# A change to a kernel

A Trainium2 kernel in raw Bass. Each change is traced through the code before it is run; then its result is given, and at the end why.

## The inputs

From the reference program:

~~~python
D_MODEL = 1024
BATCH = 1
SEQ = 256
DEPTH = 1
MEM_LEN = 256
HEAD_DIM = 128
ATTN_HEADS = 6
ATTN_KV_HEADS = 2
ATTN_GROUP = ATTN_HEADS // ATTN_KV_HEADS
WINDOW = 128
BLOCK = 128
ROPE_DIM = HEAD_DIM // 4
ROPE_THETA = 500000.0
LRU_WIDTH = 768
LRU_BLOCKS = 6
LRU_BLOCK_W = LRU_WIDTH // LRU_BLOCKS
CONV_WIDTH = 4
CONV_LEFT = CONV_WIDTH // 2
LRU_C = 8.0
MEM_HEADS = 4
N_BRANCH = 3
PEER_HEADS = 8
PEER_KEYS = 128
PEER_EXPERTS = PEER_KEYS * PEER_KEYS
PEER_QDIM = 256
PEER_HALF = PEER_QDIM // 2
PEER_TOPK = 16
PEER_CHUNK = 128
EPS = 1e-6
NEG_INF = -1e30
ATTN_Q_W = ATTN_HEADS * HEAD_DIM
ATTN_KV_W = ATTN_KV_HEADS * HEAD_DIM
MEM_Q_W = MEM_HEADS * HEAD_DIM
GATE_W = N_BRANCH * D_MODEL
IN_W = ATTN_Q_W + 2 * ATTN_KV_W + 2 * LRU_WIDTH + MEM_Q_W + GATE_W
DEPTH_2 = 2
N_MIXERS = 2
D_FF = 4 * D_MODEL
RMS_EPS = 1e-6
NEG_INF_2 = -1e30
GDN_HEADS = D_MODEL // 128
GDN_DK = 128
GDN_DV = 128
GDN_CONV = 5
GDN_CHUNK = 64
GDN_QKV = GDN_HEADS * (2 * GDN_DK + GDN_DV)
def setup_inputs(seed=0):
    out = dict(first_inputs(seed))
    for name, value in second_inputs(seed + 1).items():
        if name != "x":
            out[name + "_2"] = value
    return out
def setup_inputs(seed=0):
    import zlib
    import numpy as np
    out = dict(_drawn_inputs(seed))
    spreads = {}
    factors = {'g_mix': 2.789,
     'g_mem': 7.456,
     'gate_b': 6.191,
     'attn_sink': 64.0,
     'lru_br': 8.0,
     'lru_bi': 6.516,
     'norm_mix_2': 3.122,
     'norm_final_2': 23.495,
     'rel_bias_2': 50.368,
     'gdn_norm_w_2': 16.45,
     'g_ffn': 8.0,
     'norm_mlp_2': 8.0,
     'dswa_w_in_2': 2.858,
     'dswa_w_out_2': 2.842}
    for name, (base, spread) in spreads.items():
        noise = np.random.default_rng([zlib.crc32(name.encode()), seed]).standard_normal(out[name].shape)
        drawn = base * np.exp(spread * noise) if base else spread * noise
        out[name] = __import__('jax').numpy.asarray(drawn.astype(out[name].dtype))
    for name, factor in factors.items():
        out[name] = (out[name] * factor).astype(out[name].dtype)
    return out
~~~

## The kernel

This version passes the check below. Parts that the changes do not touch are left out, as marked.

~~~python
from contextlib import ExitStack
import numpy as np
import concourse.bass as bass
from concourse import mybir
F32 = mybir.dt.float32
I32 = mybir.dt.int32
U32 = mybir.dt.uint32
F32R = mybir.dt.float32r
ALU = mybir.AluOpType
ACT = mybir.ActivationFunctionType
AX = mybir.AxisListType
P = 128
S = 256
TT = S // P
D = 1024
KC = D // P
# ... lines 17 to 21 left out
HEADS, KV_HEADS, MEM_HEADS = 6, 2, 4
GROUP = HEADS // KV_HEADS
SCALE = float(P) ** -0.5
LRU_B = 6
# ... lines 26 to 30 left out
DS_HEADS, DS_E, DS_PER = 18, 64, 6
DS_DIL = (1, 4, 16)
# ... lines 33 to 94 left out
    before = (i[:, None] <= i[None, :]).astype(np.float32)
# ... lines 96 to 114 left out
    def up(self, instruction):
        instruction.then_inc(self.sem, 1)
        self.n += 1
    def settle(self, eng):
        eng.wait_ge(self.sem, self.turn + self.n)
# ... lines 120 to 141 left out
    def take(self, *dims):
        v = carve(self.k, self.at, *dims)
        self.at += int(np.prod(dims))
        return v
# ... lines 146 to 201 left out
    for tt in range(TT):
# ... lines 203 to 213 left out
def split_lo(k, dve, u, turn=0):
    dve.wait_ge(k.hi_ready, turn + (u - k.whole_units + 1))
    dve.tensor_tensor(k.ring_lo[:, u % RING, :], k.ring[:, u % RING, :], plain(k.w_hi[:, u % 2, :]), ALU.subtract).then_inc(k.lo_ready, 1)
# ... lines 217 to 225 left out
    for tt in range(TT):
# ... lines 227 to 270 left out
class Seam:
    def __init__(self, k, gcol, banks):
# ... lines 273 to 278 left out
        self.sums, self.mean, self.inverse = (k.small[:, at + a:at + b] for a, b in ((0, 4), (4, 6), (6, 8)))
# ... lines 280 to 282 left out
    def turn(self, pe, j):
        pe.wait_ge(self.k.x_added, self.at + j + 1)
        for c in range(2):
            for tt in range(TT):
                last = pe.transpose(self.k.ps[self.banks[j]][:, c * S + tt * P:c * S + (tt + 1) * P],
                                    self.k.x[:, tt, (2 * j + c) * P:(2 * j + c + 1) * P], self.k.ident)
        last.then_inc(self.k.x_turned, 1)
    def round_hi(self, act, j):
        act.wait_ge(self.k.x_turned, self.at + j + 1)
        for c in range(2):
            n = 2 * j + c
            last = act.activation(self.hi[:, n, :], self.k.ps[self.banks[j]][:, c * S:(c + 1) * S], ACT.Copy,
                                  scale=self.gcol[:, n:n + 1])
# ... lines 296 to 307 left out
        for tt in range(TT):
# ... lines 309 to 345 left out
class QuerySeam(Seam):
    def __init__(self, k, gcol, banks):
# ... lines 348 to 350 left out
        self.sums, self.mean, self.inverse, self.roots = (
            k.small[:, a:b] for a, b in ((32, 40), (40, 42), (42, 44), (44, 46)))
# ... lines 353 to 355 left out
        for tt in range(TT):
# ... lines 357 to 359 left out
class DoubleSeam(Seam):
    def __init__(self, k, gcol, banks):
# ... lines 362 to 364 left out
        self.x_sums, self.w_sums, self.mean, self.inner, self.both, self.product = (
            k.small[:, 4 * n:4 * n + 4] for n in range(6))
        self.roots, self.spare = k.small[:, 24:28], k.small[:, 28:29]
# ... lines 368 to 379 left out
    def factors(self, dve, own):
# ... lines 381 to 388 left out
        own.up(dve.scalar_tensor_tensor(out=e, in0=self.w_sums[:, 0:2], scalar=1.0 / D, in1=e, op0=ALU.mult,
                                        op1=ALU.add))
# ... lines 391 to 393 left out
        own.up(dve.scalar_tensor_tensor(out=e, in0=self.w_sums[:, 2:4], scalar=1.0 / D, in1=e, op0=ALU.mult,
                                        op1=ALU.add))
# ... lines 396 to 398 left out
        for tt in range(TT):
            last = dve.tensor_scalar(self.one[:, tt, :], self.k.ident, self.roots[:, 2 + tt:3 + tt], None, ALU.mult)
        last.then_inc(self.one_ready, 1)
    def take_root(self, act):
        act.wait_ge(self.factor_ready, 1)
        act.activation(self.roots, self.both, ACT.Sqrt).then_inc(self.root_ready, 1)
    def normed(self, dve):
        for tt in range(TT):
# ... lines 407 to 419 left out
class LastNorm:
    def __init__(self, k):
        self.k = k
        self.w, self.g_rows, self.junk = carve(k, 26624, TT, D), carve(k, 28672, D), carve(k, 30720, TT, 2, D // 2)
        self.sums, self.mean, self.inverse, self.root = (k.small[:, a:a + 4] for a in (0, 4, 8, 12))
        self.scaled = ctx_sem(k, "last_scaled")
# ... lines 426 to 447 left out
    def take_root(self, act, tt):
        act.wait_ge(self.mean_ready, self.steps_at + tt + 1)
        act.activation(self.root[:, tt:tt + 1], self.inverse[:, tt:tt + 1], ACT.Sqrt).then_inc(self.root_ready, 1)
    def scale_left(self, dve, tt):
        dve.wait_ge(self.root_ready, self.steps_at + tt + 1)
        dve.tensor_scalar(self.k.x[:, tt, 0:512], self.w[:, tt, 0:512], self.root[:, tt:tt + 1], None,
                          ALU.mult).then_inc(self.scaled, 1)
    def scale_right(self, act, tt):
        act.wait_ge(self.root_ready, self.steps_at + tt + 1)
        act.activation(self.k.x[:, tt, 512:D], self.w[:, tt, 512:D], ACT.Copy,
                       scale=self.root[:, tt:tt + 1]).then_inc(self.scaled, 1)
    def store(self, sp):
        for tt in range(TT):
            sp.wait_ge(self.scaled, 2 * (tt + 1))
            sp.dma_start(self.k.out[tt * P:(tt + 1) * P, :], self.k.x[:, tt, :]).then_inc(self.k.x_saved, 16)
        sp.wait_ge(self.k.x_saved, 48)
def norm_roots(k, act, src, junk, st):
    for tt in range(TT):
        act.activation(junk[:, tt, :], src[:, tt, :], ACT.Square,
                       accum_out=st[:, tt:tt + 1]).then_inc(k.squares, 1)
    act.wait_ge(k.mean_ready, k.norms + 1)
    act.activation(st[:, 6:8], st[:, 4:6], ACT.Sqrt).then_inc(k.root_ready, 1)
# ... lines 470 to 500 left out
        own.up(dve.scalar_tensor_tensor(out=p, in0=p, scalar=1.0 / c, in1=t2, op0=ALU.add, op1=ALU.mult))
        own.settle(dve)
    own.up(dve.scalar_tensor_tensor(out=p, in0=p, scalar=1.0, in1=t, op0=ALU.add, op1=ALU.mult))
# ... lines 504 to 510 left out
def done_mark(k, pe, sem):
    pe.matmul(k.ps[7][0:1, 511:512], k.ident[:, 0:1], k.ident[:, 0:1], start=True, stop=True).then_inc(sem, 1)
def mixer_layout(k):
    lay = Layout(k, 0)
# ... lines 515 to 536 left out
def projections(k):
    m, ps, U = k.mix, k.ps, FIRST
    acc, rope_ps, turn_ps = [ps[0], ps[1]], ps[5], [ps[2], ps[3], ps[4], ps[6]]
    lay = Layout(k, m.free_f)
# ... lines 541 to 550 left out
    st = [k.small[:, 8 * n:8 * n + 8] for n in range(2)]
# ... lines 552 to 555 left out
    own = k.steps
# ... lines 557 to 569 left out
    with k.nc.Block() as block:
# ... lines 571 to 581 left out
        def _(pe):
# ... lines 583 to 588 left out
            def turn(n):
                if n == 0:
                    pe.wait_ge(consts_here, 16)
                pe.wait_ge(k.scaled, TT * (n + 1))
                for j in range(4):
                    if n >= 1:
                        pe.wait_ge(open_lo, 4 * (n - 1) + j + 1)
                    for i in range(2):
                        for tt in range(TT):
                            last = pe.transpose(turn_ps[j][:, i * S + tt * P:i * S + (tt + 1) * P],
                                                scaled_rows[n][:, tt, (2 * j + i) * P:(2 * j + i + 1) * P], k.ident)
# ... lines 600 to 614 left out
            for name, units, turned, src, _ in parts:
                for n in range(units):
# ... lines 617 to 624 left out
                    elif turned:
                        unit_T_split(k, pe, U[name] + n, *src, bank)
                    else:
                        unit_N_split(k, pe, U[name] + n, src, [bank[:, 0:S], bank[:, S:2 * S]])
# ... lines 629 to 634 left out
        def _(act):
# ... lines 636 to 639 left out
            def roots(n):
                src, here, _, _ = opened[n]
                act.wait_ge(here, 16)
                for tt in range(TT):
                    act.activation(scaled_rows[n][:, tt, :], src[:, tt, :], ACT.Square,
                                   accum_out=st[n][:, tt:tt + 1]).then_inc(k.squares, 1)
                act.wait_ge(k.mean_ready, n + 1)
                act.activation(st[n][:, 6:8], st[n][:, 4:6], ACT.Sqrt).then_inc(k.root_ready, 1)
            def high(n):
# ... lines 649 to 651 left out
                for j in range(4):
                    act.wait_ge(k.turned, 4 * n + j + 1)
                    for i in range(2):
                        last = act.activation(dst[0][:, 2 * j + i, :], turn_ps[j][:, i * S:(i + 1) * S], ACT.Copy,
                                              scale=g[:, 2 * j + i:2 * j + i + 1])
# ... lines 657 to 663 left out
            for name, units, _, _, dst in parts:
                for n in range(units):
# ... lines 666 to 678 left out
                    if use == 9:
                        act.wait_ge(lam_abs, 1)
                        act.activation(soft[1], soft[0], ACT.Exp, scale=-1.0).then_inc(lam_exp, 1)
                    use += 1
        @block.vector
        def _(dve):
            def rows(n):
# ... lines 686 to 690 left out
                for tt in range(TT):
                    dve.tensor_scalar(scaled_rows[n][:, tt, :], opened[n][0][:, tt, :], st[n][:, 6 + tt:7 + tt], None,
                                      ALU.mult).then_inc(k.scaled, 1)
# ... lines 694 to 788 left out
def attention(k):
    m, ps, U = k.mix, k.ps, FIRST
    acc, score, pt, out_ps, lru_ps = [ps[0], ps[1]], [ps[2], ps[3]], ps[4], ps[6], [ps[5], ps[7]]
    lay = Layout(k, m.free)
    ptS = lay.take(2, 2, S)
    th = lay.take(2, 2, LRU_B, S)
    twice, square = lay.take(2, LRU_B, S), lay.take(LRU_B, S)
    over_xl = Layout(k, m.at_xl)
    prob, window = over_xl.take(2, TT, S), over_xl.take(TT, S)
    stat = k.small[:, 16:48]
    HN, NG, NP = HEADS + MEM_HEADS, 12, 2 * LRU_B
    AFTER_ROOT = 7
    names = ("gate_out", "lru_out", "window_here", "scores", "probs", "pt_ready", "pt_out", "pv_ready",
             "pv_out", "maxed", "exped", "lru_mm", "lru_log", "lru_exp", "lru_in", "lru_root")
    (gate_out, lru_out, window_here, scores, probs, pt_ready, pt_out, pv_ready, pv_out, maxed, exped,
     lru_mm, lru_log, lru_exp, lru_in, lru_root) = k.second_sems = [k.nc.alloc_semaphore(name=n) for n in names]
    k.nc.clear_and_free_semaphores(k.first_sems)
    own = k.steps
# ... lines 807 to 814 left out
    def flat2(ap):
        return ap.rearrange("p h s -> p (h s)")
    def pdhs(ap):
        return ap.rearrange("p d h s -> p (d h s)")
    with k.nc.Block() as block:
# ... lines 820 to 825 left out
        def _(pe):
# ... lines 827 to 850 left out
            def score_mm(t):
                if t >= 2:
                    pe.wait_ge(exped, exps_to(t - 2))
                qT = m.qmT[:, t, :] if is_mem(t) else m.qkT[:, t - MEM_HEADS, :]
                kT = m.kmT[:, t, :] if is_mem(t) else m.qkT[:, HEADS + (t - MEM_HEADS) // GROUP, :]
                for tt in range(TT):
                    last = pe.matmul(score[t % 2][:, tt * S:(tt + 1) * S], qT[:, tt * P:(tt + 1) * P], kT,
                                     start=True, stop=True)
                last.then_inc(scores, 1)
            def turn_probs(t):
                pe.wait_ge(probs, t + 1)
                if t >= 1:
                    pe.wait_ge(pt_out, t)
                for kt in range(TT):
                    for tt in range(TT):
                        last = pe.transpose(pt[:, kt * S + tt * P:kt * S + (tt + 1) * P],
                                            prob[:, t % 2, tt, kt * P:(kt + 1) * P], k.ident)
                last.then_inc(pt_ready, 1)
# ... lines 869 to 873 left out
                v = (m.vm if is_mem(t) else m.va)[:, :, g * P:(g + 1) * P]
                for kt in range(TT):
                    last = pe.matmul(out_ps[:, 0:S], v[:, kt, :], ptS[:, t % 2, kt, :],
                                     start=(kt == 0), stop=(kt == TT - 1))
                last.then_inc(pv_ready, 1)
# ... lines 879 to 892 stand in the diff
        @block.scalar
        def _(act):
            def lru_tanh(pair):
                if pair in (7, NP - 1):
                    act.wait_ge(k.unit_done, lru_place(pair // 8) + 1)
# ... lines 898 to 900 left out
                for d in range(2):
                    at = 24 + (2 * g + d) * LRU_B + h
                    act.activation(th[:, g, d, h, :], lru_ps[pair % 2][:, d * S:(d + 1) * S], ACT.Tanh, scale=0.5,
                                   bias=k.half_b[:, at:at + 1]).then_inc(lru_out, 1)
            def gate_tanh(n):
                act.wait_ge(k.unit_done, gate_place(n) + 1)
                for b in range(2):
                    act.activation(k.gatesT[:, 2 * n + b, :], acc[n % 2][:, b * S:(b + 1) * S], ACT.Tanh,
                                   scale=0.5, bias=k.half_b[:, 2 * n + b:2 * n + b + 1]).then_inc(gate_out, 1)
            def exps(t):
# ... lines 911 to 914 left out
                for tt in range(TT):
                    src = score[t % 2][:, tt * S:(tt + 1) * S] if is_mem(t) else prob[:, t % 2, tt, :]
                    act.activation(prob[:, t % 2, tt, :], src, ACT.Exp,
                                   bias=stat[:, o + 2 + tt:o + 3 + tt], scale=SCALE if is_mem(t) else 1.0,
# ... lines 919 to 921 left out
            def turned_out(t):
                act.wait_ge(pt_ready, t + 1)
                if t >= 2:
                    act.wait_ge(pv_ready, t - 1)
                act.activation(ptS[:, t % 2, :, :], halves(pt[:, :]), ACT.Copy).then_inc(pt_out, 1)
# ... lines 927 to 930 left out
            def decay(d):
                act.wait_ge(lru_log, d + 1)
                act.activation(flat2(th[:, 1, d]), flat2(th[:, 0, d]), ACT.Tanh, scale=-1.0).then_inc(lru_exp, 1)
                act.wait_ge(lru_exp, 2 * d + 1)
                act.activation(flat2(th[:, 0, d]), flat2(th[:, 0, d]), ACT.Exp).then_inc(lru_exp, 1)
            for s in range(NG):
# ... lines 937 to 952 stand in the diff
                    turned_out(s - 1)
                for pair in early_pairs(s):
                    lru_tanh(pair)
                if s in (1, 2):
                    split_hi(k, act, gate_unit(k, s + 1))
                if 1 <= s <= HN:
                    weighed_out(s - 1)
                for pair in late_pairs(s):
# ... lines 961 to 969 stand in the diff
                    act.wait_ge(pv_out, HN)
                    act.activation(m.heads_r, k.branchT[:, 0:HEADS, :], ACT.Copy)
            gate_tanh(NG - 1)
        @block.vector
        def _(dve):
# ... lines 975 to 1016 left out
            def rates(h):
                dve.wait_ge(lru_out, 2 * (h + 1))
                for d in range(2):
                    own.up(dve.tensor_scalar(th[:, 0, d, h, :], th[:, 0, d, h, :], 1.0,
                                             k.rate[:, d * LRU_B + h:d * LRU_B + h + 1], ALU.add, ALU.mult))
            def doubled(d):
                own.settle(dve)
                dve.wait_ge(lru_out, 2 * NP)
                dve.scalar_tensor_tensor(out=flat2(twice[:, d]), in0=flat2(th[:, 1, d]), scalar=1.0,
                                         in1=flat2(m.xc), op0=ALU.add, op1=ALU.mult).then_inc(lru_log, 1)
            a, om = th[:, 0], th[:, 1]
            def rest(d):
                dve.wait_ge(lru_exp, 2 * d + 2)
                own.up(dve.tensor_tensor(flat2(square), flat2(a[:, d]), flat2(a[:, d]), ALU.mult))
                own.settle(dve)
# ... lines 1032 to 1041 stand in the diff
                own.up(dve.tensor_tensor_scan(out=twice[:, 1, h, ::-1], data0=a[:, 1, h, ::-1],
                                              data1=om[:, 1, h, ::-1], initial=0.0, op0=ALU.mult, op1=ALU.add))
            for s in range(NG):
                if s < HN:
                    highest(s)
                if s == 0:
# ... lines 1048 to 1053 stand in the diff
                    for h in range(4):
                        rates(h)
                if s == 2:
                    for h in range(4, LRU_B):
                        rates(h)
                if s in (1, 2):
                    split_lo(k, dve, gate_unit(k, s + 1))
                if s == 3:
                    doubled(0)
# ... lines 1063 to 1070 stand in the diff
                if s == 10:
                    own.settle(dve)
                    own.up(dve.tensor_tensor(flat2(twice[:, 0]), flat2(twice[:, 0]), flat2(twice[:, 1]), ALU.add))
                if s == 11:
                    own.settle(dve)
                    own.up(dve.tensor_tensor(flat2(k.branchT[:, 6:12, :]), flat2(twice[:, 0]), flat2(m.gl), ALU.mult))
# ... lines 1077 to 1080 left out
def merge(k, seam):
    ps, U = k.ps, FIRST
    lay = Layout(k, 0)
# ... lines 1084 to 1091 left out
    own = k.steps
# ... lines 1093 to 1097 left out
    F = U["merge"]
# ... lines 1099 to 1248 left out
def peer(k, begin, seam):
    ps, U = k.ps, FIRST
    F, Q = U["peer"], U["peer_q"]
    k.G = carve(k, 0, KEYS, S)
    lay = Layout(k, EARLY_R * 2 * S)
# ... lines 1254 to 1269 left out
    scaled = lay.take(KC, S)
# ... lines 1271 to 1278 left out
    names = ("keys_here", "q_out", "score_mm", "score_out", "dve_prepared", "act_prepared", "half_done", "crossed", "summed",
# ... lines 1280 to 1282 left out
    (keys_here, q_out, score_mm, score_out, dve_prepared, act_prepared, half_done, crossed, summed, chosen_ready, chosen_turned,
     slots_ready, gelu_out, hot_ready, spread_mm, multiplied, spread_out, combined, weighted_round,
     weighted_ready, bank_done, query_scaled) = (ctx_sem(k, n) for n in names)
    own = k.steps
# ... lines 1287 to 1319 left out
    def tensor(pe):
        def score(h):
# ... lines 1322 to 1333 left out
            last.then_inc(score_mm, 1)
        def up(j):
            if j < 2:
                pe.wait_ge(q_out, PEER_H)
            elif j < EARLY_R:
                pe.wait_ge(gelu_out, j - 1)
            if j < EARLY_R:
                unit_T_split(k, pe, split_unit(j), *h_pair, ps[j % 2])
                return
            def free(nb):
                if j == EARLY_R:
                    pe.wait_ge(gelu_out, EARLY_R - 1 + nb)
                else:
                    pe.wait_ge(summed, 2 * (j - 1 - EARLY_R) + nb + 1)
            unit_T_banks(k, pe, split_unit(j), k.hT_hi, h_swapped, ps[0:2], half_done, free)
# ... lines 1349 to 1390 left out
        for h in range(PEER_H):
# ... lines 1392 to 1397 left out
            if h == 1:
                pe.wait_ge(k.scaled, TT * k.norms + 1)
# ... lines 1400 to 1410 left out
        for n in range(3):
            for tt in range(TT):
                o = (n % 2) * S + tt * P
                last = pe.transpose(ps[4 + n // 2][:, o:o + P], chosen[:, n, tt, :], k.ident)
# ... lines 1415 to 1423 left out
    def scalar(act):
# ... lines 1425 to 1429 left out
        act.activation(begin.roots, begin.inverse, ACT.Sqrt).then_inc(k.root_ready, 1)
        act.wait_ge(k.root_ready, k.norms + 1)
        for h in range(PEER_H + 1):
# ... lines 1433 to 1436 left out
            if h >= 1:
                act.wait_ge(score_mm, h)
                for tt in range(TT):
                    last = act.activation(sc[:, h - 1, tt].rearrange("p q k -> p (q k)"),
                                          ps[2 + (h - 1) % 2][:, tt * S:(tt + 1) * S], ACT.Copy,
                                          scale=begin.roots[:, tt:tt + 1])
# ... lines 1443 to 1446 left out
            if h == 2:
                act.wait_ge(query_scaled, 1)
                act.activation(flat(k.hT_hi), flat(scaled), ACT.Copy).then_inc(k.rounded_out, 1)
        def gelu(j):
            if j < EARLY_R:
                act.wait_ge(k.unit_done, F + j + 1)
                act.activation(flat(k.G[:, 2 * j:2 * j + 2, :]), ps[j % 2][:, :], ACT.Gelu_apprx_tanh)\
# ... lines 1454 to 1457 left out
        def copy(g):
            act.wait_ge(multiplied, g + 1)
            c = 2 * present(g)
            act.activation(slots_of(k.G, g * GROUP_T)[:, c:, :],
# ... lines 1462 to 1480 left out
        round_up = lambda d, at: act.activation(weighted_hi[:, d % 2], k.G[:, at, :], ACT.Copy)\
# ... lines 1482 to 1499 left out
        act.activation(seam.spare, k.ident[:, 0:1], ACT.Sqrt)
        def body(d, i):
# ... lines 1502 to 1508 left out
            round_up(d + 1, bass.ds(i * 8 + 2 * (d + 1), 2))
# ... lines 1510 to 1522 left out
    def vector(dve):
# ... lines 1524 to 1536 left out
        def factor():
# ... lines 1538 to 1544 left out
            for tt in range(TT):
                last = dve.tensor_scalar(begin.one[:, tt, :], k.ident, begin.roots[:, tt:tt + 1], None, ALU.mult)
            last.then_inc(k.scaled, 1)
# ... lines 1548 to 1552 left out
        for n in range(KC):
            turned = ps[begin.banks[n // 2]][:, (n % 2) * S:(n % 2 + 1) * S]
            last = dve.scalar_tensor_tensor(out=scaled[:, n, :], in0=turned, scalar=begin.gcol[:, n:n + 1],
                                            in1=begin.spread, op0=ALU.mult, op1=ALU.mult)
        last.then_inc(query_scaled, 1)
        for h in range(PEER_H):
            if h == 1:
                dve.wait_ge(k.rounded_out, k.rounds + 1)
                dve.wait_ge(k.x_saved, 16)
                dve.tensor_tensor(k.x_r[:, :], flat(scaled), plain(flat(k.hT_hi)), ALU.subtract).then_inc(dve_prepared, 1)
# ... lines 1563 to 1582 left out
        for out_f, src in zip(part_f, half + [where]):
            own.up(dve.tensor_copy(out_f, src))
        own.settle(dve)
        by_16, by_4, in_4, in_16, whole = part_f
        own.up(dve.scalar_tensor_tensor(out=half_f[0], in0=by_4, scalar=float(TOPK - NEAR_A), in1=by_16, op0=ALU.subtract,
                                        op1=ALU.max))
        own.up(dve.scalar_tensor_tensor(out=in_16, in0=whole, scalar=float(NEAR_A * TOPK), in1=in_16, op0=ALU.is_lt,
                                        op1=ALU.mult))
# ... lines 1591 to 1639 left out
        def multiply(g):
# ... lines 1641 to 1644 left out
            at = slots_of(k.G, g * GROUP_T)[:, 0:c, :]
            dve.tensor_tensor(at, at, bank[g][:, :].rearrange("p (t n) -> p n t", t=GROUP_T)[:, 0:c, :],
                              ALU.mult).then_inc(multiplied, 1)
        def combine(j, g):
            t = g * GROUP_T
            dve.wait_ge(gelu_out, j + 1)
            act, at = halves(ps[2 + j % 2][:, :]), k.G[:, 2 * j:2 * j + 2, :]
# ... lines 1652 to 1657 left out
        take = lambda d, at: dve.tensor_tensor(weighted_lo[:, d % 2], k.G[:, at, :], plain(weighted_hi[:, d % 2]),
# ... lines 1659 to 1708 left out
def gdn_layout(k):
    g = k.gdn = Kernel()
    lay = Layout(k, 0)
# ... lines 1712 to 1722 left out
    small = [k.gdn_small[:, n] for n in range(7)]
    g.g, g.beta, g.G, g.negG, g.eG, g.kd, g.nbe = small
# ... lines 1725 to 1741 left out
def gdn_project(k, seam):
# ... lines 1743 to 1746 left out
    lay = Layout(k, g.at_A)
# ... lines 1748 to 1753 left out
    th, rate = lay.take(TT, 16), lay.take(16)
# ... lines 1755 to 1764 left out
    g.scaled, g.evacuated, g.first_z_out, g.cleared = inv_used, gdn_raw, first_z_out, zeros_set
# ... lines 1766 to 1768 left out
    own = k.steps
# ... lines 1770 to 1783 left out
    def conv_side(dve, n, j):
        for b in range(2):
            tap = taps[:, 24 * j + 2 * n + b:24 * j + 2 * n + b + 1]
            src, dst = padded[:, n % 2, b, j:j + S], g.qkvT[:, 2 * n + b, :]
# ... lines 1788 to 1810 left out
    def tensor(pe):
# ... lines 1812 to 1850 left out
        for n in range(10):
# ... lines 1852 to 1858 left out
            if n == 7:
                pe.wait_ge(sums_ready, 1)
                pe.transpose(turned_G, g.G.rearrange("p s h -> p (s h)"), k.ident).then_inc(g_turned, 1)
# ... lines 1862 to 1869 left out
    def scalar(act):
# ... lines 1871 to 1881 left out
        for n in range(12):
# ... lines 1883 to 1886 left out
            for b in range(2):
                act.activation(g.qkvT[:, 2 * n + b, :], halves(ps[n % 2][:, :])[:, b, :], ACT.Copy,
                               scale=taps[:, middle + b:middle + b + 1])
# ... lines 1890 to 1895 left out
            if n == 9:
# ... lines 1897 to 1899 left out
                act.activation(inv_r[lower, :], inv[upper, :], ACT.Sqrt).then_inc(inv_root, 1)
                act.activation(inv[lower, :], inv[upper, :], ACT.Sqrt).then_inc(inv_root, 1)
                act.activation(inv_r[upper, :], inv[upper, :], ACT.Sqrt).then_inc(inv_root, 1)
            if 1 <= n <= 10:
                silu(act, n - 1)
            if n == 3:
                act.wait_ge(ab_mm, 2)
                act.activation(th, b_of, ACT.Tanh, scale=0.5).then_inc(ab_act, 1)
            if n == 4:
                act.wait_ge(dt_abs, 1)
                act.activation(soft[1], soft[0], ACT.Exp, scale=-1.0).then_inc(dt_exp, 1)
            if n == 8:
                act.wait_ge(sums_ready, 3)
                act.activation(g.eG, g.G, ACT.Exp).then_inc(sums_exp, 1)
                act.activation(g.kd, g.kd, ACT.Exp)
                act.wait_ge(g_turned, 1)
                for s in range(4):
                    last = act.activation(g.row_parts[0][0:SYS, s, :], turned_G, ACT.Copy,
                                          scale=g.rows_of[:, s:s + 1])
# ... lines 1919 to 1922 left out
    def vector(dve):
# ... lines 1924 to 1952 left out
        def scale(n):
# ... lines 1954 to 1972 left out
        def sums_out():
            dve.wait_ge(sums_mm, 1)
            total4 = g.total.rearrange("p (s h) -> p s h", s=4)
            dve.tensor_copy(g.G, SUMS[:, 0:32].rearrange("p (s h) -> p s h", s=4)).then_inc(sums_ready, 1)
# ... lines 1977 to 1979 left out
            dve.tensor_scalar(g.negG, g.G, -1.0, None, ALU.mult).then_inc(sums_ready, 1)
            dve.tensor_tensor(g.kd, total4, g.G, ALU.subtract).then_inc(sums_ready, 1)
# ... lines 1982 to 2019 left out
def gdn_solve(k, seam):
# ... lines 2021 to 2033 left out
    lay = Layout(k, g.at_A)
    v1, state = lay.take(2 * H, P), lay.take(2 * H, P)
    rhs, v2 = g.kq.rearrange("p h (d n) -> p (h d) n", d=2), carve(k, g.at_v, 2 * H, P)
    lay = Layout(k, g.at_kdec + 2 * H * S)
# ... lines 2038 to 2051 left out
    own = k.steps
# ... lines 2053 to 2076 left out
    def tensor(pe):
        def keys(h):
            pe.wait_ge(g.scaled, min(6 + h, H))
# ... lines 2080 to 2096 left out
        def natural(h):
            if h >= 2:
                pe.wait_ge(natural_out, h - 1)
            for n, src in enumerate((g.kT, g.vT)):
                for tt in range(TT):
                    last = pe.transpose(NAT[h % 2][:, (2 * n + tt) * P:(2 * n + tt + 1) * P],
                                        src[:, h, tt * P:(tt + 1) * P], k.ident)
            last.then_inc(natural_mm, 1)
        k.whole_units += WHOLE_Z
        for h in range(H):
            if h == 0:
                pe.wait_ge(g.evacuated, H + H // 2)
            elif h == 1:
# ... lines 2110 to 2228 left out
        def read_out(q):
# ... lines 2230 to 2232 left out
            pe.matmul(ps[4 + q][:, :], k.ident, group(from_state, q), start=True, stop=False)
# ... lines 2234 to 2243 left out
        def turn(q):
            pe.wait_ge(o_scaled, q + 1)
            for c in range(4):
                last = pe.transpose(ps[q][:, c * P:(c + 1) * P], o[:, 4 * q + c, :], k.ident)
            last.then_inc(o_turned, 1)
        out_bank = lambda n, tt: ps[(4 + 2 * n + tt) % 8][:, 0:S]
        def out_of(n, tt, parts, heads, final=(2, H - 1)):
# ... lines 2251 to 2281 left out
    def scalar(act):
        for h in range(H):
# ... lines 2284 to 2286 left out
            for s in range(2):
                act.activation(g.dA[:, h % 2, s, :], RA[h % 2][:, s * P:(s + 1) * P], ACT.Exp, scale=-1.0,
                               bias=g.G[:, s, h:h + 1])
            for s in range(4):
                last = act.activation(g.intraT[:, h, s, :], RI[h % 2][:, s * P:(s + 1) * P], ACT.Exp,
                                      bias=g.negG[:, s, h:h + 1])
# ... lines 2293 to 2299 left out
        def natural(h):
            act.wait_ge(natural_mm, h + 1)
            nat = NAT[h % 2]
            for tt in range(TT):
                act.activation(g.kdec[:, h, tt, :], nat[:, tt * P:(tt + 1) * P], ACT.Copy,
                               scale=g.kd[:, 3 * tt, h:h + 1])
            for t in range(2):
                act.activation(g.bv[:, h, t, :], nat[:, (2 + t) * P:(3 + t) * P], ACT.Copy,
                               scale=g.beta[:, t, h:h + 1])
            act.activation(g.bv[:, h, 2:4, :], halves(nat[:, 2 * P:4 * P]), ACT.Copy).then_inc(natural_out, 1)
        act.activation(o_root[:, 0:1], k.ident[:, 0:1], ACT.Silu)
# ... lines 2311 to 2333 left out
        def e_copy(batch, bank):
            act.wait_ge(e_mm, batch + 1)
            for to, _ in blocks:
                last = act.activation(side_E[batch][rows(to)], banked(bank, B, rows(to)), ACT.Copy, scale=-1.0)
            last.then_inc(e_out, 1)
        def wide_copy(batch):
# ... lines 2340 to 2342 left out
            for c in range(2):
                last = act.activation(wide_E[batch % 2][0:Q, c::2, :],
                                      ps[batch][c * Q:(c + 1) * Q, 0:4 * Q].rearrange("p (s n) -> p s n", n=Q),
                                      ACT.Copy, scale=-1.0)
# ... lines 2347 to 2363 left out
        def solution(mm, out, dst, bank, s):
            for q in range(GROUPS):
# ... lines 2366 to 2368 left out
                for hh in range(2):
                    h = 2 * q + hh
                    last = act.activation(dst[:, 2 * h + 1, :], by_way[:, hh, 1, :], ACT.Copy,
                                          scale=g.beta[:, s, h:h + 1])
# ... lines 2373 to 2378 left out
        act.activation(o_root[:, 0:1], k.ident[:, 0:1], ACT.Sqrt)
        for q in range(GROUPS):
            act.wait_ge(qs_mm, q + 1)
            for c in range(4):
                h, tt = 2 * q + c // 2, c % 2
                last = act.activation(from_state[:, 4 * q + c, :], ps[4 + q][:, c * P:(c + 1) * P], ACT.Copy,
                                      scale=g.eG[:, 2 - tt, h:h + 1])
# ... lines 2386 to 2391 left out
        for q in range(GROUPS):
# ... lines 2393 to 2397 left out
            act.activation(o_root[:, 4 * q:4 * q + 4], o_sum[:, 4 * q:4 * q + 4], ACT.Sqrt, scale=1.0 / P,
                           bias=o_eps[:, 0:1]).then_inc(o_roots, 1)
# ... lines 2400 to 2527 left out
def mlp(k, layer, seam, following=None, ending=None):
# ... lines 2529 to 2533 left out
    own = k.steps
# ... lines 2535 to 2559 left out
        def up(i, first):
            for n in range(RING):
                if not first:
                    pe.wait_ge(sum_square, i * (2 * RING) + (2 * (B + n - RING) + 1))
                if first and n == 0:
                    seam.unit(pe, F1, ps[0], 3)
                else:
                    unit_T_wide(k, pe, F1 + n, k.hT_hi, k.h_both, ps[2 * n:2 * n + 2], turn=i * RING)
# ... lines 2568 to 2606 left out
    def scalar(act):
        def turn(i, first, last=False):
            for n in range(RING):
# ... lines 2610 to 2625 left out
                act.activation(mid_hi[:, bass.ds(i * (2 * RING) + 2 * n, 2), :], mid[:, n % 2], ACT.Copy)\
# ... lines 2627 to 2649 left out
    def vector(dve):
# ... lines 2651 to 2654 left out
        def turn(i, first=False, last=False):
            for n in range(RING):
# ... lines 2657 to 2675 left out
                at = bass.ds(i * (2 * RING) + 2 * n, 2)
# ... lines 2677 to 2703 left out
                ending.inverse_mean(dve, own, tt)
                ending.scale_left(dve, tt)
    return Stage(tensor=tensor, scalar=scalar, vector=vector)
def load_bias(k, pool, j, here):
# ... lines 2708 to 2714 stand in the diff
    G, E, J = len(DS_DIL), DS_E, DS_PER
    lay = Layout(k, 0)
    d.qkT = lay.take(18, S)
# ... lines 2718 to 2724 stand in the diff
    stat = k.small[:, 16:48]
    spread, scaled_one = k.slots[:, 0, :], k.slots[:, 1:3, 0:P]
    last_vT = k.slots[:, 0, :]
    LAST_V = F + 13
    names = ("ds_root", "ds_scaled_one", "ds_row_mm", "ds_row_out", "ds_out_of", "tables_here", "bias_mm", "bias_ready", "ds_scores", "ds_scaled", "ds_maxed", "ds_exped",
             "ds_probs", "ds_turned", "ds_pt_out", "ds_pv", "ds_o_round", "ds_o_split")
    (root_ready, one_scaled, row_mm, row_out, ds_out, tables_here, bias_mm, bias_ready, scores, scaled, maxed, exped, probs, turned, pt_out, pv, o_round,
     o_split) = (ctx_sem(k, n) for n in names)
    here = [ctx_sem(k, f"ds_bias_here{n}") for n in range(2)]
    own = k.steps
    V_UNITS = (0, 1, 3, 2, 4)
    early_bank = lambda n: n % 4 if n < 9 else n % 2
    score_bank = lambda p, g, j: ps[2 + j if p else 2 + 2 * g + j]
    out_rows = lambda j: slice(E * (j % 2), E * (j % 2) + E)
    def used_half(flat_unit):
        return flat_unit.rearrange("p (c n) -> p c n", c=8)[:, :, 0:P]
    def low_half(pool, u, part):
        n = u - k.whole_units
        pool.wait_ge(k.hi_ready, n + 1)
        pool.wait_ge(k.lo_ready, n)
        pool.tensor_tensor(part(k.ring_lo[:, u % RING, :]), part(k.ring[:, u % RING, :]),
                           plain(part(k.w_hi[:, u % 2, :])), ALU.subtract).then_inc(k.lo_ready, 1)
    def gpsimd(pool):
        pool.wait_ge(k.unit_done, F)
        pool.dma_start(rel[0:BUCKETS, :], k.args["rel_bias"]).then_inc(tables_here, 16)
        pool.dma_start(hot[0:BUCKETS, :], k.args["hot"]).then_inc(tables_here, 16)
        pool.dma_start(seen[0:DS_HEADS, :], k.args["seen"]).then_inc(tables_here, 16)
        pool.wait_ge(bias_ready, 1)
# ... lines 2753 to 2763 stand in the diff
            bank = ps[early_bank(n)]
            if n >= 9:
                pe.wait_ge(ds_out, n - 1)
            elif n >= 4:
# ... lines 2768 to 2770 left out
            elif n < 9:
# ... lines 2772 to 2787 left out
        def score(p, g):
            if p >= 1:
                pe.wait_ge(scaled, 2 * (G * p + g))
            c = (J * g + 2 * p) // 2
            for tt in range(TT):
                for j in range(2):
                    rows = out_rows(j)
                    last = pe.matmul(score_bank(p, g, j)[:, tt * S:(tt + 1) * S], d.qkT[rows, c, tt * P:(tt + 1) * P],
                                     d.qkT[rows, 9 + c, :], start=True, stop=True)
            last.then_inc(scores, 1)
        def turn(j, groups=range(G)):
            pe.wait_ge(probs, j + 1)
            for g in groups:
                q = G * j + g
                if q >= 2:
                    pe.wait_ge(pt_out, q - 1)
                for kt in range(TT):
                    for tt in range(TT):
                        last = pe.transpose(ps[4 + q % 2][:, kt * S + tt * P:kt * S + (tt + 1) * P],
                                            sc[:, j % 2, g, tt, kt * P:(kt + 1) * P], k.ident)
                last.then_inc(turned, 1)
        def weigh(p, g):
            if p >= 1 and g == 0:
                pe.wait_ge(o_split, 2 * p)
            pe.wait_ge(pt_out, G * (2 * p + 1) + g + 1)
            for kt in range(TT):
                for j in range(2):
                    h = J * g + 2 * p + j
                    last = pe.matmul(ps[6 + g // 2][out_rows(j), (g % 2) * S:(g % 2 + 1) * S],
                                     d.v[:, kt, E * h:E * h + E], ptS[:, j, g, kt, :], start=(kt == 0),
# ... lines 2818 to 2839 left out
        for g in range(G):
# ... lines 2841 to 2857 left out
        def last_v(m):
            hi, lo = unit_parts(k, LAST_V)
            w, h = ((hi, k.hT_hi), (hi, k.hT_lo), (lo, k.hT_hi))[m]
            split_ready(k, pe, LAST_V, m)
# ... lines 2862 to 2882 left out
        for tt in range(TT):
            last = pe.transpose(ps[1][:, S + tt * P:S + (tt + 1) * P], last_vT[:, tt * P:(tt + 1) * P], k.ident)
# ... lines 2885 to 2890 left out
        pe.wait_ge(scaled, 2 * G * 3)
# ... lines 2892 to 2902 left out
        for g in range(G):
# ... lines 2904 to 2939 left out
    def scalar(act):
        def evacuate(n):
            act.wait_ge(k.unit_done, F + n + 1)
            v = V_UNITS[n - 9]
            for tt in range(TT):
                last = act.activation(d.v[:, tt, v * S:(v + 1) * S], ps[n % 2][:, tt * S:(tt + 1) * S], ACT.Copy,
                                      scale=seam.root[:, tt:tt + 1])
            last.then_inc(ds_out, 1)
        def exps(j):
            o = 16 * (j % 2)
            act.wait_ge(maxed, j + 1)
            for tt in range(TT):
                act.activation(sc[:, j % 2, :, tt, :], sc[:, j % 2, :, tt, :], ACT.Exp,
                               bias=stat[:, o + 2 + tt:o + 3 + tt],
                               accum_out=stat[:, o + 4 + tt:o + 5 + tt]).then_inc(exped, 1)
        def turned_out(j, groups=range(G)):
            if j >= 2:
                act.wait_ge(pv, 2 * (j // 2))
            for g in groups:
                q = G * j + g
                act.wait_ge(turned, q + 1)
                act.activation(ptS[:, j % 2, g], halves(ps[4 + q % 2][:, :])[:, :, ::-1], ACT.Copy)\
                   .then_inc(pt_out, 1)
        def last_v_out():
            act.wait_ge(row_mm, 2)
            for tt in range(TT):
                last = act.activation(d.v[:, tt, 4 * S:4 * S + P], ps[1][:, S + tt * P:S + (tt + 1) * P], ACT.Copy,
                                      scale=seam.root[:, tt:tt + 1])
# ... lines 2968 to 2978 left out
        act.activation(seam.root, seam.inverse, ACT.Sqrt).then_inc(root_ready, 1)
# ... lines 2980 to 2989 left out
        turned_out(0, (0, 1))
        split_hi(k, act, F + 12)
        turned_out(0, (2,))
        turned_out(1, (0, 1, 2))
        evacuate(11)
        act.wait_ge(k.w_loaded[LAST_V % RING], 16 * (LAST_V // RING + 1))
        act.wait_ge(k.unit_done, LAST_V - 1)
        act.activation(used_half(k.w_hi[:, LAST_V % 2, :]), used_half(k.ring[:, LAST_V % RING, :]), ACT.Copy)\
# ... lines 2998 to 3002 left out
        turned_out(2)
        turned_out(3)
        split_hi(k, act, O)
        act.wait_ge(k.unit_done, LAST_V + 1)
# ... lines 3007 to 3012 left out
        turned_out(4)
        turned_out(5)
        round_out(2)
        for n in range(2, 5):
            split_hi(k, act, O + n)
        following.round_hi(act, 0)
        split_hi(k, act, O + 5)
        following.round_hi(act, 1)
        following.round_hi(act, 2)
    def vector(dve):
        def biased(p):
            for j in range(2):
                dve.wait_ge(here[j], 16 * TT * (p + 1))
            if p >= 1:
                dve.wait_ge(turned, 2 * G * p)
            for g in range(G):
# ... lines 3029 to 3035 stand in the diff
                        highest(j)
# ... lines 3037 to 3042 stand in the diff
            own.up(dve.tensor_reduce(stat[:, o:o + 2], sc[:, j, g], AX.X, ALU.max))
        def highest(j):
            o = 16 * j
            own.settle(dve)
            dve.tensor_reduce(stat[:, o + 2:o + 4], stat[:, o + 8:o + 8 + 2 * G].rearrange("p (g t) -> p t g", g=G),
# ... lines 3048 to 3059 left out
        def split_out(c):
            for n, (at, src) in enumerate(((slice(c, c + 4, 3), halves(ps[6][:, :])),
                                           (slice(c + 6, c + 7), ps[7][:, 0:S].rearrange("p (a s) -> p a s", a=1)))):
                dve.wait_ge(o_round, 2 * c + n + 1)
                dve.tensor_tensor(d.oT[1][:, at, :], src, plain(d.oT[0][:, at, :]), ALU.subtract)\
# ... lines 3065 to 3082 left out
        for tt in range(TT):
            dve.tensor_scalar(scaled_one[:, tt, :], k.ident, seam.root[:, tt:tt + 1], None, ALU.mult)\
# ... lines 3085 to 3087 left out
        for n in range(9):
            evacuate(n)
            if 1 <= n < 8:
                split_lo(k, dve, F + n + 2)
            if n == 2:
                dve.wait_ge(bias_mm, 1)
# ... lines 3094 to 3100 stand in the diff
        split_lo(k, dve, F + 12)
        biased(1)
        split_out(0)
        weights(2)
        weights(3)
# ... lines 3106 to 3180 left out
def build(nc, args, out):
# ... lines 3182 to 3187 left out
    with ExitStack() as stack:
# ... lines 3189 to 3209 left out
        k.small = sb("small", [P, 64])
# ... lines 3211 to 3216 left out
        k.ident = k.consts[:, CON["ident"]:CON["ident"] + P]
# ... lines 3218 to 3223 left out
        k.scaled, k.turned, k.norm_steps = ctx_sem(k, "scaled"), ctx_sem(k, "turned"), Count(ctx_sem(k, "norm_steps"))
# ... lines 3225 to 3252 left out
def lay_out(i):
# ... lines 3254 to 3278 left out
    ds = np.concatenate([i["dswa_w_in_2"][0], np.zeros((D, P), np.float32)], 1)
    units["ds_in"] = columns(ds)
# ... lines 3281 to 3319 left out
~~~

## The check

Each version is built for the chip and then run in the instruction-level simulator with its race detector on. The run must end, and the outputs must be finite and agree with the reference within bounds. A version can fail by a data race, a semaphore race, a deadlock, NaN or inf, wrong values, a read of memory that it has not written, or a refusal by the build. The simulator fills memory that was never written with NaN and refuses most reads of bytes that still belong to an earlier tile.

## Change 1, to the kernel above

~~~diff
--- before.py
+++ after.py
@@ -879,14 +879,17 @@
             score_mm(0)
             for s in range(NG):
                 gate_half(s, 0)
-                if 1 <= s <= HN:
+                if 1 <= s <= HN and s != AFTER_ROOT:
                     turn_probs(s - 1)
                 for pair in early_pairs(s):
                     lru(pair)
                 gate_half(s, 1)
+                if s == AFTER_ROOT:
+                    turn_probs(s - 1)
+                    score_mm(s + 1)
                 if 1 <= s <= HN:
                     weigh(s - 1)
-                if s + 1 < HN:
+                if s + 1 < HN and s != AFTER_ROOT:
                     score_mm(s + 1)
                 for pair in late_pairs(s):
                     lru(pair)
@@ -937,16 +940,16 @@
                 turn_first = 3 <= s <= HN
                 if s == 0:
                     split_hi(k, act, gate_unit(k, 1))
-                elif s != AFTER_ROOT:
+                else:
                     gate_tanh(s - 1)
-                else:
-                    turned_out(s - 1)
                 if 3 <= s < NG - 1:
                     split_hi(k, act, gate_unit(k, s + 1))
-                if s == AFTER_ROOT:
-                    gate_tanh(s - 1)
-                elif turn_first:
+                if turn_first:
                     turned_out(s - 1)
+                if s == AFTER_ROOT - 1:
+                    act.activation(k.small[:, 60:61], k.ident[:, 0:1], ACT.Sqrt)
+                    act.wait_ge(lru_in, 2)
+                    act.activation(pdhs(th[:, 1]), pdhs(th[:, 1]), ACT.Sqrt, scale=0.25).then_inc(lru_root, 1)
                 if s < HN:
                     exps(s)
                 if 1 <= s <= HN and not turn_first:
@@ -961,9 +964,6 @@
                     lru_tanh(pair)
                 if s in (3, 4):
                     decay(s - 3)
-                if s == AFTER_ROOT - 1:
-                    act.wait_ge(lru_in, 2)
-                    act.activation(pdhs(th[:, 1]), pdhs(th[:, 1]), ACT.Sqrt, scale=0.25).then_inc(lru_root, 1)
                 if s == NG - 1:
                     k.whole_units = 2
                     split_hi(k, act, U["merge"])
@@ -1032,10 +1032,9 @@
                 dve.scalar_tensor_tensor(out=flat2(om[:, d]), in0=flat2(square), scalar=1.0, in1=flat2(om[:, d]),
                                          op0=ALU.add, op1=ALU.mult).then_inc(lru_in, 1)
                 dve.wait_ge(lru_in, d + 1)
-            def driven():
+            def driven(d):
                 dve.wait_ge(lru_root, 1)
-                own.up(dve.tensor_tensor(pdhs(om), pdhs(om), pdhs(twice), ALU.mult))
-                own.settle(dve)
+                own.up(dve.tensor_tensor(flat2(om[:, d]), flat2(om[:, d]), flat2(twice[:, d]), ALU.mult))
             def scan(h):
                 own.up(dve.tensor_tensor_scan(out=twice[:, 0, h, :], data0=a[:, 0, h, :], data1=om[:, 0, h, :],
                                               initial=0.0, op0=ALU.mult, op1=ALU.add))
@@ -1048,6 +1047,8 @@
                     split_lo(k, dve, gate_unit(k, 1))
                 if 3 <= s < NG - 1:
                     split_lo(k, dve, gate_unit(k, s + 1))
+                if s == AFTER_ROOT - 1:
+                    driven(0)
                 if s < HN:
                     weights(s)
                 if s == 1:
@@ -1063,8 +1064,9 @@
                     doubled(1)
                 if s in (4, 5):
                     rest(s - 4)
-                if s == 7:
-                    driven()
+                if s == AFTER_ROOT:
+                    driven(1)
+                    own.settle(dve)
                 if 8 <= s <= 10:
                     scan(2 * (s - 8))
                     scan(2 * (s - 8) + 1)
@@ -2708,7 +2710,7 @@
     G = len(DS_DIL)
     for tt in range(TT):
         src = bass.AP(k.bias_dram.tensor, j * DELTAS + tt * P, [[1, P], [DS_PER * DELTAS, G], [1, S]])
-        pool.dma_start(k.ds.bias[:, j % 2, :, tt * S:(tt + 1) * S], src).then_inc(here, 16)
+        pool.dma_start(k.ds.bias[:, j % 4, :, tt * S:(tt + 1) * S], src).then_inc(here, 16)
 def ds_layer(k, seam, following):
     ps, F, O = k.ps, FIRST["ds_in"], FIRST["ds_out"]
     d = k.ds = Kernel()
@@ -2718,7 +2720,7 @@
     d.v = lay.take(TT, 5 * S)
     d.oT = [k.mid_r.rearrange("p a c s -> p (a c) s")[:, lay.at // S + 9 * n:lay.at // S + 9 * n + 9, :] for n in range(2)]
     lay.take(18, S)
-    bias = d.bias = lay.take(2, G, TT * S)
+    bias = d.bias = lay.take(4, G, TT * S)
     rel, hot, seen, table = (lay.take(n) for n in (DS_HEADS, DELTAS, DELTAS, DELTAS))
     sc = lay.take(2, G, TT, S)
     ptS = lay.take(2, G, 2, S)
@@ -2753,11 +2755,10 @@
         pool.dma_start(k.bias_dram, table[0:DS_HEADS, :]).then_inc(k.bias_stored, 16)
         pool.wait_ge(k.bias_stored, 16)
         for j in range(J):
-            if j >= 2:
-                pool.wait_ge(scaled, 2 * G * (j // 2))
-            if j == 4:
-                low_half(pool, LAST_V, used_half)
+            if j >= 4:
+                pool.wait_ge(scaled, 2 * G * (j // 2 - 1))
             load_bias(k, pool, j, here[j % 2])
+        low_half(pool, LAST_V, used_half)
         low_half(pool, O, lambda flat_unit: flat_unit)
     def tensor(pe):
         def unit(n):
@@ -3029,7 +3030,7 @@
                 dve.wait_ge(scores, G * p + g + 1)
                 for j in range(2):
                     dve.scalar_tensor_tensor(out=sc[:, j, g].rearrange("p t s -> p (t s)"),
-                                             in0=score_bank(p, g, j)[:, :], scalar=E ** -0.5, in1=bias[:, j, g, :],
+                                             in0=score_bank(p, g, j)[:, :], scalar=E ** -0.5, in1=bias[:, (2 * p + j) % 4, g, :],
                                              op0=ALU.mult, op1=ALU.add).then_inc(scaled, 1)
                     if g == G - 1:
                         highest_of(p, g, j)
@@ -3037,6 +3038,8 @@
                 if g < G - 1:
                     for j in range(2):
                         highest_of(p, g, j)
+                if (p, g) == (0, 1):
+                    split_lo(k, dve, F + 10)
         def highest_of(p, g, j):
             o = 16 * j + 8 + 2 * g
             dve.wait_ge(scaled, 2 * (G * p + g) + j + 1)
@@ -3094,7 +3097,6 @@
                 dve.tensor_tensor(table[0:DS_HEADS, :], ps[6][0:DS_HEADS, :], seen[0:DS_HEADS, :], ALU.add)\
                    .then_inc(bias_ready, 1)
         biased(0)
-        split_lo(k, dve, F + 10)
         weights(0)
         split_lo(k, dve, F + 11)
         weights(1)
~~~

### Trace

1. The hunks, in order.
 - Attention PE: at s=7, `turn_probs(6)` and `score_mm(8)` move after `gate_half(7, 1)`.
 - Attention ACT: `gate_tanh`, `split_hi`, `turned_out` run in that order at s=7 too. A one-element Sqrt writes `k.small[:, 60:61]`, and the large Sqrt on `th[:, 1]` now precedes `exps(6)`.
 - The old Sqrt at the end of s=6 goes.
 - Attention DVE: `driven` splits by d. `driven(0)` comes before `weights(6)`; `driven(1)` and a settle come at s=7.
 - `load_bias` indexes `j % 4`; `d.bias` grows from 2 slots to 4.
 - Pool loop: waits start at j=4 with `2 * G * (j // 2 - 1)`; `low_half(LAST_V)` follows the loop.
 - `biased` reads slot `(2 * p + j) % 4`; `split_lo(F + 10)` moves inside `biased(0)` after g=1.

2. PE at s=7. `score_mm(8)` waits `exped, exps_to(6)`, and `exps(6)` is in ACT's s=6 turn. `turn_probs(6)` waits `probs` 7 and `pt_out` 6, from `weights(6)` on DVE and `turned_out(5)` on ACT, both in turn s=6. `weigh(6)` follows with its `pt_out` producer `turned_out(6)`, which ACT reaches without needing anything from PE beyond `turn_probs(6)` and gate unit 6. No cycle appears.

3. Does moving the Sqrt ahead of `exps(6)` lock anything? ACT waits `lru_in` 2. DVE supplies it in `rest(1)`, at s=5, after waiting `lru_exp` 4 from `decay(1)` at ACT's s=4. DVE at s=6 runs `highest(6)`, `split_lo` of gate 7, then `driven(0)`, which waits `lru_root` 1. ACT before the Sqrt needs `gate_tanh(5)`, `split_hi` of gate 7 and `turned_out(5)`, whose `turn_probs(5)` depends on no DVE work later than s=5. `exps(6)` comes after the Sqrt and needs `highest(6)`, already issued. The order is acyclic.

4. Data of the split product. `driven(0)` and `driven(1)` together cover `th[:, 1, 0:2]`, each with matching `twice[:, d]`. `twice` was written in `doubled`, whose `lru_log` increment precedes `decay`, whose `lru_exp` was awaited by DVE. `own.settle(dve)` stands after `driven(1)`, before `scan(0)` at s=8, and settles every counted step, `driven(0)` included. Both products are complete before a scan overwrites `twice[:, 0, h]`. This closes.

5. The dummy Sqrt: column 60 lies inside `[P, 64]`, outside `stat` (16:48), and its value is read by no printed line. The input `k.ident` is a constant in SBUF. Whether some unprinted seam uses column 60 at that moment cannot be seen.

6. Space in the ds arena, in fp32 words: qkT 4608, v 2560, reserved 4608, making 11776; bias 4*3*512 = 6144, making 17920. If DELTAS is 512 (`seen` is added to a whole 512-column bank), the tables take 18 + 1536, making 19474; sc 3072 and ptS 3072 end at 25618. `LastNorm` carves up to 32768, so the arena reaches that far with over 7,000 words to spare. Other live carves in the range 22546 to 25618 are not printed.

7. Bias slots. Loads j=0..5 write slots 0,1,2,3,0,1. Reads: p=0 takes 0,1; p=1 takes 2,3; p=2 takes 4%4=0 and 5%4=1. Right slots. Reuse of slots 0 and 1 at j=4,5 waits `scaled >= 6*(2-1) = 6`, which is all six reads of p=0. The WAR side closes.

8. Do the completion waits still identify their loads? `load_bias` issues two DMAs per j, each `.then_inc(here, 16)`, with `here[j % 2]`. So `here[0]` receives 32 from j=0, 32 from j=2, 32 from j=4. The reader waits `dve.wait_ge(here[j], 16 * TT * (p + 1))`: 32 at p=0, 64 at p=1, 96 at p=2.
 - Before the change, j=2 waited `scaled >= 6`. That count comes only after DVE passed `here[0] >= 32` and `here[1] >= 32`, so at most one load's two DMAs were outstanding on each semaphore.
 - After the change, j=0,1,2,3 issue with no wait between them. Four DMAs, worth 64, are outstanding on `here[0]` while DVE waits for 32.

9. Could the single Pool queue order them? The Trainium skill's DMA page says that nothing orders DMAs across the 16 engines. It also says that two DMAs in flight sharing a semaphore let a wait for the first be met by early engine completions of the second, with stale data seen on trn2. With `here[0]` at 32 made of, say, 28 increments of j=0 and 4 of j=2, DVE would read slot 0 before four shares land. No other wait in `biased(0)` covers the loads: `scores` comes from PE, and the removed `scaled` wait was the only separator.

10. The same at the next turn: j=4 issues once `scaled` is 6. DVE has then passed only 32 on `here[0]`, so j=2 may still be in flight and its `>= 64` can be met partly by j=4. `here[1]` behaves alike with j=1, 3 and 5.

11. Remaining Pool and DVE moves. `low_half(LAST_V)` waits `hi_ready` and `lo_ready >= n`; the loads ahead of it now wait only for `scaled` 6, which DVE reaches in `biased(0)`. `split_lo(F + 10)` still follows F+9 (from n=7 of the evacuation loop) and precedes F+11, so the `lo_ready` count keeps its order. The ACT lines producing its high half are left out (2980 to 2989), so a cycle there cannot be tested; no printed line shows one.

12. Weighing: the attention reorder closes on printed waits, and the slot indexing is consistent. The fault is the shared `here` semaphores, which lose their separation on every schedule because j=2 and j=3 issue unconditionally. The ambiguous wait in `biased(0)` is met before any output is compared. Stale bias bytes would be its consequence, but the semaphore itself is the first thing to be flagged. The forecast is a semaphore race.

Verdict before the run: it fails with a semaphore race (chance of passing: 7 in 100).

### Result

The version failed with a semaphore race.

~~~text
SemaphoreRace: DVE (I-16875) waits for semaphore $253 ds_bias_here0 >= 32, which can be met by Pool (I-4282) (incremented it to 16), Pool (I-4283) (incremented it to 32) and also by Pool (I-4286) (incremented it to 48), Pool (I-4287) (incremented it to 64): on hardware the wait may pass after either.
~~~

## Trying a fix

Step 8 found it: on `ds_bias_here0`, I-4282 and I-4283 (to 32) are load 0, I-4286 and I-4287 (to 64) load 2. The repair must keep separately awaited loads off one semaphore; keying `here` by pair does so with the existing two semaphores and unconditional loads.

~~~diff
--- before.py
+++ after.py
@@ -2758,5 +2758,5 @@
             if j >= 4:
                 pool.wait_ge(scaled, 2 * G * (j // 2 - 1))
-            load_bias(k, pool, j, here[j % 2])
+            load_bias(k, pool, j, here[(j // 2) % 2])
         low_half(pool, LAST_V, used_half)
         low_half(pool, O, lambda flat_unit: flat_unit)
@@ -3023,6 +3023,5 @@
     def vector(dve):
         def biased(p):
-            for j in range(2):
-                dve.wait_ge(here[j], 16 * TT * (p + 1))
+            dve.wait_ge(here[p % 2], 2 * 16 * TT * (p // 2 + 1))
             if p >= 1:
                 dve.wait_ge(turned, 2 * G * p)
~~~

Loads 0 and 1 bring `here[0]` to 64, loads 2 and 3 bring `here[1]` to 64, and each wait counts all of its pair. Loads 4 and 5 follow `scaled` 6, hence the first wait, and bring `here[0]` to 128, the count for p=2. No semaphore is added. The remaining risk is a fault hidden so far: the larger `d.bias` may overlap an unprinted carve, or the moved `split_lo(k, dve, F + 10)` may meet unprinted waits. A pass is more likely. Chance of passing: 79 in 100.

The patched version passed the check.

The pass bears out that keying `here` by pair removes the race the message names. The patch cures the fault: each wait now counts every increment that can arrive on its semaphore before it passes. The sentence before the patch that separately awaited loads must be kept off one semaphore asked too much: loads 4 and 5 still share `here[0]` with loads 0 and 1, and this is safe because they are issued only after the wait for 64 has passed. It gives up no part of the change and no overlap, since `biased` already waited for both loads of a pair before reading. The moved splits and the attention hunks passed only together, so none is proven alone; the patched version was not run on a chip.

## Why change 1 failed

The rule comes from the Trainium skill's DMA page and from the message: a wait must not be reachable by increments, which it does not count, of a later DMA still in flight on the same semaphore. Before the change, `pool.wait_ge(scaled, 2 * G * (j // 2))` kept the loads of the next pair back until DVE had passed both waits of the pair before.

A chip could be harmed too: the same page says engines finish independently, and reports stale data on trn2 when two in-flight DMAs share one semaphore. Stale bias here is not run.

The trace in hindsight. The forecast of the trace was right. Step 8 decided it, and step 9 tied it to the DMA rule; the message confirms the count of step 8. Two details were wrong without bearing on the result. Step 1 says that `score_mm(8)` moves after `gate_half(7, 1)`, but it already stood after it, and the change moves it ahead of `weigh(6)`. Step 2 leaves out that `turned_out(6)` also waits for `pv_ready` 5, which `weigh(4)` supplies in PE's turn s=5. The reuse case of step 10 and the same fault on `here[1]` are not run, since the check stopped at the first wait.

The pass of the patched version, which keeps the attention reorder, four bias slots and the moved splits, settles for the simulator the doubts of steps 5, 6 and 11 about column 60, other carves and a cycle. Those steps rested partly on left-out lines, and step 6 on 512 for `DELTAS`, inferred from the printed add of `seen` to a whole bank.

To carry over. When extra buffer slots let DMA loads issue earlier, check that a later load's increments on a shared semaphore are either counted by the wait, or ordered after that wait or after the increments that it counts; the removed slot wait may have been what ordered them.
